# A change to a kernel

A Trainium2 kernel in Tile. Each change is traced through the code before it is run; then its result is given, and at the end why.

## The inputs

From the reference program:

~~~python
D_MODEL = 1024
BATCH = 1
SEQ = 256
DEPTH = 1
CHUNK = 64
Q_BLOCK = 128
MLA_HEADS = 8
Q_LORA = 384
KV_LORA = 256
NOPE_DIM = 64
ROPE_DIM = 32
V_DIM = 64
ROPE_THETA = 10000.0
POOL_WIDTH = 512
POOL_WINDOWS = (2, 4, 8, 16)
N_POOL_GROUPS = len(POOL_WINDOWS)
POOL_GROUP_DIM = POOL_WIDTH // N_POOL_GROUPS
MEM_LEN = 256
MEM_HEADS = 4
MEM_HEAD_DIM = D_MODEL // MEM_HEADS
N_GROUPS = 4
EXPERTS_PER_GROUP = 8
N_EXPERTS = N_GROUPS * EXPERTS_PER_GROUP
EXPERT_FF = 256
TOP_K = 2
EPS = 1e-6
IN_SPLITS = tuple(int(v) for v in np.cumsum([Q_LORA, KV_LORA, ROPE_DIM, POOL_WIDTH, D_MODEL]))
IN_COLS = Q_LORA + KV_LORA + ROPE_DIM + POOL_WIDTH + 2 * D_MODEL
DEPTH_2 = 2
GRID_W = 64
HEAD_DIM = 64
A_Q_HEADS = 8
A_KV_HEADS = 2
A_GROUP = A_Q_HEADS // A_KV_HEADS
B_HEADS = 4
B_V_DIM = 2 * HEAD_DIM
A_WIDTH = A_Q_HEADS * HEAD_DIM
B_WIDTH = B_HEADS * B_V_DIM
A_Q_COLS = A_Q_HEADS * HEAD_DIM
A_KV_COLS = A_KV_HEADS * HEAD_DIM
B_QK_COLS = 2 * B_HEADS * HEAD_DIM
N_BRANCH = 2
def setup_inputs(seed=0):
    out = dict(first_inputs(seed))
    for name, value in second_inputs(seed + 1).items():
        if name != "x":
            out[name + "_2"] = value
    return out
def setup_inputs(seed=0):
    import zlib
    import numpy as np
    out = dict(_drawn_inputs(seed))
    spreads = {}
    factors = {'mix_norm_g': 4.214,
     'q_norm_g': 8.0,
     'kv_norm_g': 7.362,
     'xattn_norm_g': 8.0,
     'mem_norm_g': 7.152,
     'b_router_group': 8.0,
     'b_router_expert': 4.045,
     'final_norm_g': 3.037,
     'ada_b_2': 4.83,
     'norm_g_2': 7.346,
     'qk_g_2': 8.0,
     'lam_p_2': 3.19,
     'subln_g_2': 38.707,
     'b_gate_2': 51.074,
     'final_g_2': 8.304}
    for name, (base, spread) in spreads.items():
        noise = np.random.default_rng([zlib.crc32(name.encode()), seed]).standard_normal(out[name].shape)
        drawn = base * np.exp(spread * noise) if base else spread * noise
        out[name] = __import__('jax').numpy.asarray(drawn.astype(out[name].dtype))
    for name, factor in factors.items():
        out[name] = (out[name] * factor).astype(out[name].dtype)
    return out
~~~

## The kernel

This version passes the check below. Parts that the changes do not touch are left out, as marked.

~~~python
import math
from contextlib import ExitStack
import numpy as np
import concourse.bass as bass
import concourse.tile as tile
from concourse import mybir
from concourse.bass import ds
F32 = mybir.dt.float32
F32R = mybir.dt.float32r
I32 = mybir.dt.int32
AF = mybir.ActivationFunctionType
ALU = mybir.AluOpType
AX = mybir.AxisListType
PSUM = bass.MemoryType.PSUM
P = 128
D = 1024
S = 256
NT = 2
KD = D // P
EPS = 1e-6
NEG = -1.0e30
FF = 2816
FB = 256
NFB = FF // FB
DEPTH2 = 2
CAP = 32
MIX_S4 = 9
MOE_URG = 300
MOE_R0 = 2
MOE_WX = 3
MOE_SP = 2
MOE_T = 0
MOE_WP = 2
# ... lines 34 to 40 stand in the diff
N_RAW = 4
N_HI = 8
LAG = 2
def _constants():
    c = {}
    p = np.arange(P)
    c["ident"] = np.eye(P, dtype=np.float32)
    c["ones"] = np.ones((P, P), np.float32)
    tri = (p[:, None] < p[None, :]).astype(np.float32)
    iota = np.broadcast_to(np.arange(CAP, dtype=np.float32), (P, CAP))
    down = np.broadcast_to(np.arange(8, 0, -1, dtype=np.float32), (P, 8))
    blk = np.zeros((P, NGRP, 32), np.float32)
    for j in range(NGRP):
        blk[p, j, EPG * j + p // CAP] = 1.0
    c["moe"] = np.concatenate([tri, iota, blk.reshape(P, -1), down], axis=1)
    mq = np.zeros((2, S), np.float32)
    mk = np.zeros((2, S), np.float32)
    mq[0, 0:64] = 1.0
    mk[0, 64:] = NEG
# ... lines 60 to 64 left out
    for g, w in enumerate((2, 4, 8, 16)):
# ... lines 66 to 89 left out
def _kp(w):
    k, n = w.shape
    return w.reshape(k // P, P, n).transpose(1, 0, 2).reshape(P, -1)
# ... lines 93 to 123 left out
COL_OFF, NCOL = _offsets([(n, _COLW[n]) for n, _ in _COLS])
ROW_OFF, NROW = _offsets([(n, w) for n, w, _ in _ROWS])
ROW_W = {n: w for n, w, _ in _ROWS}
class Piece:
    __slots__ = ("key", "kind", "n", "src", "off", "raw", "hi", "lo", "tag", "t_load", "t_hi", "place")
    def __init__(self, key, kind, n, src):
        self.key, self.kind, self.n, self.src = key, kind, n, src
        self.off = self.raw = self.hi = self.lo = self.tag = None
        self.t_load = self.t_hi = -LAG
    def half(self, i):
        if self.tag is None and len(self.place[0]) == 2:
            return self.place[0][i]
        raw = self.place[0][0] if self.tag is None else self.raw
        return raw[:, i * 512:(i + 1) * 512]
class Stream:
    def __init__(self, K, order):
        self.K = K
        self.rec = order is None
        self.order = [] if order is None else order
        self.pos = self.i_dma = self.i_hi = self.i_lo = self.clock = 0
        self.live = {"raw": 0, "hi": 0, "lo": 0}
        self.cap = {"raw": N_RAW, "hi": N_HI, "lo": N_HI}
        self.hold = math.inf
        self.extra = []
        self.deferred = []
        self.ada_done = {}
    def _load(self, p, tag):
        K = self.K
        p.tag, p.t_load = tag, self.clock
        if tag is None:
            p.place = self.extra.pop(0)
            n = PIECE // len(p.place[0])
            for i, x in enumerate(p.place[0]):
                K.nc.sync.dma_start(x, K.piece_ap(p)[:, i * n:(i + 1) * n])
        else:
            self.live[tag] += 1
            p.raw = K.wpool.tile([P, PIECE], F32, name="w", tag=tag, bufs=self.cap[tag])
            K.nc.sync.dma_start(p.raw[:, : p.n], K.piece_ap(p))
    @staticmethod
    def _halves(p):
        return [slice(c, min(c + 512, p.n)) for c in range(0, p.n, 512)]
    def _hi(self, p):
        K = self.K
        self.live["hi"] += 1
        p.t_hi = self.clock
        p.hi = K.wpool.tile([P, PIECE], F32R, name="whi", tag="hi", bufs=N_HI)
        for sl in self._halves(p):
            K.nc.scalar.activation(p.hi[:, sl], p.raw[:, sl], AF.Copy)
    def _lo(self, p):
        K = self.K
        self.live["lo"] += 1
        p.lo = K.wpool.tile([P, PIECE], F32R, name="wlo", tag="lo", bufs=N_HI)
        for sl in self._halves(p):
            K.nc.vector.tensor_sub(p.lo[:, sl], p.raw[:, sl], p.hi[:, sl].bitcast(F32))
        self.live[p.tag] -= 1
        p.raw = None
    def pump(self, upto=-1, raw=N_RAW):
        if self.rec:
            return
        order, live, cap = self.order, self.live, dict(self.cap, raw=raw)
        moved = True
        while moved:
            moved = False
            while self.i_lo < self.i_hi:
                p = order[self.i_lo]
                must = self.i_lo <= upto
                if self.i_lo >= self.hold and p.kind != "R" and not must:
                    break
                if p.kind == "S":
                    if live["lo"] >= cap["lo"] or not must and self.clock - p.t_hi < LAG:
                        break
                    self._lo(p)
                elif p.kind == "A":
                    if not must and self.clock - p.t_load < LAG:
                        break
                    self._ada(p)
                self.i_lo += 1
                moved = True
            while self.i_hi < self.i_dma:
                p = order[self.i_hi]
                if p.kind == "S":
                    if self.i_hi >= self.hold and self.i_hi > upto:
                        break
                    if live["hi"] >= cap["hi"] or live["lo"] >= cap["lo"] or self.i_hi > upto and self.clock - p.t_load < LAG:
                        break
                    self._hi(p)
                self.i_hi += 1
                moved = True
            while self.i_dma < len(order):
# ... lines 213 to 219 stand in the diff
                moved = True
    def hold_after(self, n):
        if not self.rec:
            at = [i for i, p in enumerate(self.order) if i >= self.pos and p.kind == "S"]
            self.hold = at[n] if n < len(at) else math.inf
    def _run_deferred(self, force=None):
        keep = []
        for due, name, fn in self.deferred:
            if due <= self.clock or name == force:
                fn()
            else:
                keep.append((due, name, fn))
        self.deferred = keep
    def get(self, key, kind, n, src):
        self.clock += 1
        if self.rec:
            p = Piece(key, kind, n, src)
            self.order.append(p)
            self._load(p, "raw")
            if kind == "S":
                self._hi(p)
                self._lo(p)
            return p
        while self.order[self.pos].kind == "A":
            self.pump(self.pos)
            self.pos += 1
        p = self.order[self.pos]
        assert p.key == key, (p.key, key)
        self.pump(self.pos)
        self._run_deferred()
        assert p.kind == "R" or p.lo is not None
        self.pos += 1
        return p
    def done(self, *ps):
        for p in ps:
            if p.kind == "S":
                self.live["hi"] -= 1
                self.live["lo"] -= 1
            elif p.tag is not None:
                self.live[p.tag] -= 1
            elif p.place[1]:
                self.extra.append(p.place)
            p.raw = p.hi = p.lo = None
        self.pump()
    def _ada(self, p):
        _, l, m, i = p.key
        self.K.ada_piece(l, m, i, p.raw)
        self.live[p.tag] -= 1
        p.raw = None
        if i == KD - 1:
            self.deferred.append((self.clock + 2, (l, m), lambda: self.K.ada_finish(l, m)))
    def ada_need(self, l, m):
        if (l, m) not in self.ada_done:
            if self.rec:
                self.order.append(Piece(("need", l, m), "N", 0, None))
                for i in range(KD):
                    p = Piece(("ada", l, m, i), "A", PIECE, None)
                    self._load(p, "raw")
                    self._ada(p)
            else:
                at = next((i for i, p in enumerate(self.order) if p.key == ("ada", l, m, KD - 1)))
                if self.i_lo <= at:
                    self.pump(at)
            self._run_deferred((l, m))
        return self.ada_done[(l, m)]
def _ada_src(l, m, i):
    return lambda inp: inp["ada_w_2"][l][i * P:(i + 1) * P, m * D:(m + 1) * D]
def plan(order):
    seq = [p for p in order if p.kind != "N"]
    need = {}
    n = 0
    for p in order:
        if p.kind == "N":
# ... lines 293 to 295 left out
    first = next(i for i, p in enumerate(seq) if p.key[0] == "ffn")
    moe = next(i for i, p in enumerate(seq) if p.kind == "R")
    vecs = sorted(need)
    at = []
    early = vecs[:ADA_EARLY]
    k = 0
    tot = KD * len(early)
    for l, m in early:
        for i in range(KD):
            at.append((8 + (moe - 16 - 8) * (k + 1) / tot, (l, m, i)))
# ... lines 306 to 308 left out
    tot = KD * len(late)
    k = 0
    for l, m in late:
        for i in range(KD):
            at.append((first + 12 + (end - first - 12) * (k + 1) / tot, (l, m, i)))
            k += 1
    cap = len(seq)
    for i in reversed(range(len(at))):
        l, m, q = at[i][1]
        cap = min(cap, need[(l, m)] - 8 - (KD - 1 - q), at[i][0])
        at[i] = (cap, at[i][1])
    out = []
    j = 0
    for i, p in enumerate(seq):
        while j < len(at) and at[j][0] <= i:
            l, m, q = at[j][1]
            out.append(Piece(("ada", l, m, q), "A", PIECE, _ada_src(l, m, q)))
            j += 1
        out.append(Piece(p.key, p.kind, p.n, p.src))
# ... lines 328 to 330 left out
class Kernel:
    def __init__(self, ctx, tc, aps, order, stop=None):
# ... lines 333 to 336 left out
        self.wpool = e(tc.tile_pool(name="wpool", bufs=1))
        self.psum = e(tc.tile_pool(name="psum", bufs=1, space=PSUM))
        self._tags = {}
        self.S = Stream(self, order)
# ... lines 341 to 344 left out
    def piece_ap(self, p):
        if self.S.rec:
            return self.a["w"][0: P * p.n].rearrange("(p n) -> p n", p=P)
        if p.kind == "R":
            return self.a["wm"][p.off][:, : p.n]
        return self.a["w"][p.off: p.off + P * p.n].rearrange("(p n) -> p n", p=P)
    def ct(self, shape, dt=F32, name="c", tag=None, bufs=1):
        return self.cpool.tile(shape, dt, name=name, tag=tag or name, bufs=bufs)
    def ps(self, tag, name="ps"):
        bufs = {"acc": 4, "mm": 2, "tr": 2}[tag]
        return self.psum.tile([P, 512], F32, name=name, tag=tag, bufs=bufs)
    def load(self, dst, src):
        self.tc.keep_in_program_order(self.nc.scalar.dma_start(dst, src))
    def row(self, dst, name, off=0, n=None, pin=True):
        n = ROW_W[name] if n is None else n
# ... lines 360 to 365 left out
    def mm3(self, out, xh, xl, wh, wl, start, stop):
        mm = self.nc.tensor.matmul
        mm(out, lhsT=xh, rhs=wh, start=start, stop=False)
        mm(out, lhsT=xh, rhs=wl, start=False, stop=False)
        mm(out, lhsT=xl, rhs=wh, start=False, stop=stop)
# ... lines 371 to 393 left out
    def ss(self, dst, src, scale=1.0):
        junk = self.ct([P, 512], mybir.dt.bfloat16, name="junk")
# ... lines 396 to 406 left out
    def split_T(self, hi, lo, src, gain=None):
        A, V = self.nc.scalar, self.nc.vector
        if gain is None:
            A.activation(hi, src, AF.Copy)
            V.tensor_sub(lo, src, hi.bitcast(F32))
        else:
            A.activation(hi, src, AF.Identity, scale=gain)
            V.scalar_tensor_tensor(lo, src, gain, hi.bitcast(F32), op0=ALU.mult, op1=ALU.subtract)
    def transpose_split(self, hi, lo, src, kts, t, k0=0):
        for b in range(0, kts, 4):
# ... lines 417 to 421 left out
            sl = (slice(None), slice(k0 + b, k0 + b + n), slice(t * P, (t + 1) * P))
            self.split_T(hi[sl], lo[sl], ov)
    def defer(self, n, fn):
        self._later.append([n, fn])
    def tick(self):
        due = []
        for x in self._later:
            x[0] -= 1
            if x[0] <= 0:
                due.append(x)
# ... lines 432 to 438 left out
    def dense(self, name, hi, lo, kt, width, src, evac, cb=512, tag="acc", outer=None, mid=None, pre=None, post=None):
# ... lines 440 to 442 left out
        else:
            groups = [([b], b == 0 and mid is not None or b == nb - 1 and post is not None) for b in range(nb)]
        for gi, (blocks, out) in enumerate(groups):
            last = gi == len(groups) - 1
            parts = []
            for b in blocks:
                n = min(cb, width - b * cb)
                per = min(kt, PIECE // n)
                parts += [(b, n, g, min(per, kt - g)) for g in range(0, kt, per)]
            got, outs = {}, {}
            steps = [(t, q) for t in range(NT) for q in parts] if out else [(t, q) for q in parts for t in range(NT)]
            for si, (t, (b, n, g, gn)) in enumerate(steps):
                if (b, g) not in got:
                    sl = (g * P, (g + gn) * P, b * cb, b * cb + n)
                    got[b, g] = self.S.get((name, b, g), "S", gn * n,
                                           lambda inp, sl=sl: _kp(src(inp)[sl[0]:sl[1], sl[2]:sl[3]]))
# ... lines 459 to 462 left out
                for k in range(gn):
                    sk = (slice(None), g + k, slice(t * P, (t + 1) * P))
                    self.mm3(o, hi[sk], lo[sk], p.hi[:, k * n:(k + 1) * n], p.lo[:, k * n:(k + 1) * n],
                             g + k == 0, g + k == kt - 1)
                if last and post is not None and si == len(steps) - 1:
                    post(0)
                if g + gn == kt:
                    evac(t, b, o)
                    if pre is not None:
                        pre(t, b)
                if t == 1:
                    self.S.done(p)
                if gi == 0 and mid is not None and t == 0 and (b, n, g, gn) == parts[-1]:
# ... lines 476 to 480 left out
    def run(self, gen):
        for _ in gen:
# ... lines 483 to 494 left out
    def ada_piece(self, l, m, i, raw):
        V = self.nc.vector
        if i == 0:
            self.ada_acc = self.ct([P, D], name="adaacc", bufs=2)
        acc = self.ada_acc
        c = self.c_act[:, i:i + 1]
        for sl in (slice(0, 512), slice(512, D)):
            if i == 0:
                V.tensor_scalar(acc[:, sl], raw[:, sl], c, None, op0=ALU.mult)
            else:
                V.scalar_tensor_tensor(acc[:, sl], raw[:, sl], c, acc[:, sl], op0=ALU.mult, op1=ALU.add)
        self.ada_accs[(l, m)] = acc
    def ada_finish(self, l, m):
        nc = self.nc
        acc = self.ada_accs.pop((l, m))
        if m % 3 == 2:
            r = self.ct([P, D], name="growt", tag="grow", bufs=3)
            self.row(r, "ada_b", (l * 9 + m) * D, D)
            for h in range(2):
                o = self.ps("tr")
                nc.tensor.matmul(o, lhsT=self.ones, rhs=acc[:, h * 512:(h + 1) * 512], start=True, stop=True)
                nc.vector.tensor_add(r[:, h * 512:(h + 1) * 512], r[:, h * 512:(h + 1) * 512], o)
        else:
            r = self.ct([P, KD], name="acolt", tag="acol", bufs=6)
            o = self.ps("tr")
            for k in range(KD):
                nc.tensor.matmul(o[:, k: k + 1], lhsT=acc[:, k * P:(k + 1) * P], rhs=self.ones[:, 0:1],
                                 start=True, stop=True)
            nc.vector.tensor_add(r, o[:, :KD], self.gcol("ada_b", (l * 9 + m) * 8, 8))
# ... lines 524 to 526 left out
        self.S.ada_done[(l, m)] = r
    def xs_tile(self, dt=F32, name="xs"):
        return self.cpool.tile([P, D], dt, name=name, tag="xs", bufs=2)
    def gain_row(self, name, pin=True):
        r = self.ct([P, D], name="growt", tag="grow", bufs=3)
        self.row(r, name, pin=pin)
        return r
    def build(self):
# ... lines 535 to 537 left out
        self.h = [self.ct([P, D], name=f"h{t}") for t in range(NT)]
        self.cst = self.ct([P, 256], name="cst")
        self.ident, self.ones = self.cst[:, 0:128], self.cst[:, 128:256]
        self.cols = self.ct([P, NCOL], name="cols")
        self.xh = self.ct([P, KD, S], F32R, name="xh")
        self.xl = self.ct([P, KD, S], F32R, name="xl")
        self.ada_accs = {}
        self.c_act = self.ct([P, 8], name="c_act")
# ... lines 546 to 549 left out
        self.S.pump(raw=2)
# ... lines 551 to 553 left out
        self.S.pump()
# ... lines 555 to 559 left out
        for f in (self.mixer, self.cross_moe, self.block2):
            norm = f(norm)
            if self.stop == f.__name__ or norm is None:
                break
        self.flush()
        if norm is not None and not isinstance(norm, NormOut):
# ... lines 566 to 569 left out
    def mixer(self, nrm):
# ... lines 571 to 573 left out
        with self.phase("mix1") as pool:
            def s4(shape, dt=F32, name="s4"):
                return pool.tile(shape, dt, name=name, tag="s4", bufs=12)
            def pt(shape, name="pt"):
                return pool.tile(shape, F32, name=name, tag="pt", bufs=4)
            kvrow = pt([P, 256], "kvrow")
            qrow = pt([P, 384], "qrow")
            self.row(kvrow, "kv_norm_g")
            self.row(qrow, "q_norm_g")
            pos = self.ct([P, 2], I32, name="pos")
            invf = self.ct([P, 16], name="invf")
            self.load(pos, a["pos"])
            self.load(invf, a["invf"])
            cs = self.ct([P, 2, 2, 16], name="cs")
            rs = nrm.rs
            def tables():
                posf = self.small(2)
                V.tensor_copy(posf, pos)
                ang = self.ct([P, 2, 16], name="ang")
                for t in range(NT):
                    V.tensor_scalar(ang[:, t], invf, posf[:, t: t + 1], None, op0=ALU.mult)
                kk = self.ct([P, 2, 16], name="kk")
# ... lines 596 to 615 left out
            kvT = [s4([P, 2, S], F32R, name="kvT") for _ in range(2)]
            qnT = [s4([P, 3, S], F32R, name="qnT") for _ in range(2)]
# ... lines 618 to 633 left out
            self.run(self.dense("w_kv", self.xh, self.xl, 8, 288, lambda i: w_in(i)[:, 384:672], kvz_ev, cb=288,
                                mid=lambda: nrm.post(1)))
            tables()
            self.run(self.dense("w_q", self.xh, self.xl, 8, 384, lambda i: w_in(i)[:, 0:384], qz_ev, cb=384))
            kc = [s4([P, 8, 96], name="kc") for _ in range(2)]
# ... lines 639 to 652 left out
            pw = pt([P, 4, P], "pw")
# ... lines 654 to 658 left out
            for t in range(NT):
                kr = kvz[:, t, 256:288].unsqueeze(1)
                o = self.ct([P, 2, 1, 16], name="ro", bufs=2)
                rope(kr, t, 1, o[:, 0], o[:, 1])
                V.tensor_copy(kc[t][:, :, 64:96], kr.to_broadcast([P, 8, 32]))
            self.run(self.dense("w_u", self.xh, self.xl, 8, 512, lambda i: w_in(i)[:, 672:1184], u_ev))
            self.flush()
            self.run(self.dense("kv_up", kvT[0], kvT[1], 2, 1024, lambda i: i["w_kv_up"][0], kv_ev))
            qc = [s4([P, 8, 96], name="qc") for _ in range(2)]
            def q_ev(t, b, o):
                V.tensor_scalar(qc[t][:, 4 * b:4 * b + 4, :], o.rearrange("p (h c) -> p h c", h=4), rq[t], None, op0=ALU.mult)
                tmp = pt([P, 2, 4, 16])
# ... lines 671 to 673 left out
            for gp in range(2):
                o = self.ps("acc")
# ... lines 676 to 681 left out
            ga = [s4([P, D], name=f"ga{t}") for t in range(NT)]
            gb = [s4([P, D], name=f"gb{t}") for t in range(NT)]
# ... lines 684 to 694 left out
            poolT = [s4([P, 4, S], F32R, name="poolT") for _ in range(2)]
            def pool_y():
                for gp in range(2):
                    o = self.ps("acc")
# ... lines 699 to 705 left out
            self._filler = [
                self.dense("w_gb", self.xh, self.xl, 8, 1024, lambda i: w_in(i)[:, 2208:3232], gate_ev(gb)),
                self.dense("w_pb", poolT[0], poolT[1], 4, 1024, lambda i: i["w_pool_branch"][0], pb_ev),
                self.dense("w_ga", self.xh, self.xl, 8, 1024, lambda i: w_in(i)[:, 1184:2208], gate_ev(ga)),
# ... lines 710 to 714 left out
            def head_T(half):
                for src, m in ((qc, 0), (kc, 1)):
                    x = s4([98, 4, S], name="qkT")
                    qkT.append(x)
# ... lines 719 to 729 left out
            def scores(hp):
# ... lines 731 to 741 left out
                p0, p1 = pt([P, 2, P], "p0"), pt([P, 2, S], "p1")
# ... lines 743 to 750 left out
            def values(hp, p0, p1, rc):
                pTs = []
                for jj in range(2):
                    o = self.ps("tr")
                    self.tr(o[:, 0:P], p0[:, jj])
                    self.tr(o[:, P:2 * P], p1[:, jj, 0:P])
                    self.tr(o[:, 2 * P:3 * P], p1[:, jj, P:S])
                    pT = pt([P, 3, P], "pT")
                    if jj == 0:
                        V.tensor_copy(pT, o[:, : 3 * P].rearrange("p (j c) -> p j c", j=3))
                    else:
                        A.activation(pT, o[:, : 3 * P].rearrange("p (j c) -> p j c", j=3), AF.Copy)
                    pTs.append(pT)
                self.fill(1)
                ov = self.ps("tr")
                for jj in range(2):
                    hd = 2 * hp + jj
                    pT = pTs[jj]
                    T.matmul(ov[:, jj * 128: jj * 128 + 64], lhsT=pT[:, 0], rhs=vv[:, 0, hd], start=True, stop=True)
                    T.matmul(ov[:, jj * 128 + 64: jj * 128 + 128], lhsT=pT[:, 1], rhs=vv[:, 0, hd], start=True, stop=False)
                    T.matmul(ov[:, jj * 128 + 64: jj * 128 + 128], lhsT=pT[:, 2], rhs=vv[:, 1, hd], start=False, stop=True)
                rv = rc.rearrange("p (t j) -> p j t", t=2).unsqueeze(3).to_broadcast([P, 2, 2, 64])
                V.tensor_tensor(OO[:, :, 2 * hp:2 * hp + 2, :].rearrange("p t j d -> p j t d"),
                                ov[:, :256].rearrange("p (j t d) -> p j t d", j=2, t=2), rv, op=ALU.mult)
# ... lines 775 to 777 left out
            for hp in range(4):
# ... lines 779 to 782 left out
                values(hp, *p)
                self.fill(2)
            OT = [s4([P, 4, S], F32R, name="OT") for _ in range(2)]
# ... lines 786 to 792 left out
            yT = lambda t: self.transpose_split(self.xh, self.xl, ga[t], KD, t)
            self.run(self.dense("w_ab", OT[0], OT[1], 4, 1024, lambda i: i["w_attn_branch"][0], ab_ev, outer=2, post=yT))
            nxt = NormGain(self, "xattn_norm_g")
            self.run(self.dense("w_mo", self.xh, self.xl, 8, 1024, lambda i: i["w_mix_out"][0], self.res_ev(0.5),
# ... lines 797 to 799 left out
    def res_ev(self, f):
        def ev(t, b, o):
            d = self.h[t][:, b * 512:(b + 1) * 512]
            self.nc.vector.scalar_tensor_tensor(d, o, f, d, op0=ALU.mult, op1=ALU.add)
        return ev
# ... lines 805 to 807 left out
    def cross(self, nrm, pool):
        nc, a = self.nc, self.a
        A, V, T = nc.scalar, nc.vector, nc.tensor
        def s8(shape, dt=F32, name="s8"):
            return pool.tile(shape, dt, name=name, tag="s8", bufs=6)
        def pt(shape, name="pt"):
            return pool.tile(shape, F32, name=name, tag="pt", bufs=5)
        mem = s8([P, 2, D], name="mem")
# ... lines 816 to 818 left out
        mT = [s8([P, KD, S], F32R, name="mT") for _ in range(2)]
        mrs = [None, None]
        rs = nrm.rs
        mkT = s8([P, KD, S], name="mkT")
        mv = s8([P, 2, D], name="mv")
        def mem_T(t):
# ... lines 825 to 828 left out
            mrs[t] = self.rstd(st, D)
            self.defer(1, lambda: self.transpose_split(mT[0], mT[1], mem[:, t], KD, t))
# ... lines 831 to 835 left out
        def T_ev(dst, r, blk):
            def f(t, b, o):
                k = pt([P, 512], "zT")
# ... lines 839 to 845 left out
        qT = s8([P, KD, S], name="qT")
        def proj(b):
            sl = slice(b * 512, (b + 1) * 512)
            sv = slice(D + b * 512, D + (b + 1) * 512)
            return [
                self.dense(f"w_xq{b}", self.xh, self.xl, 8, 512, lambda i: i["w_xq"][0][:, sl], T_ev(qT, rs, b),
# ... lines 852 to 862 left out
        OO = s8([P, 2, 4, S], name="OO")
        def scores(hp, t):
# ... lines 865 to 873 left out
            p = pt([P, 2, S], "p")
            for u in range(2):
                A.activation(p[:, u], sc[:, u * S:(u + 1) * S], AF.Exp, bias=mx[:, u:u + 1], scale=SC,
                             accum_out=mx[:, 2 + u:3 + u])
            rc = self.small(2, "rc")
            V.reciprocal(rc, mx[:, 2:4])
            return p, rc
        def values(hp, t, p, rc):
            o = self.ps("tr")
            for u in range(2):
                for k in range(2):
                    self.tr(o[:, (2 * u + k) * P:(2 * u + k + 1) * P], p[:, u, k * P:(k + 1) * P])
            pT = pt([P, 2, 2, P], "pT")
            V.tensor_copy(pT, o.rearrange("p (u k c) -> p u k c", u=2, k=2))
            self.fill(1)
            ov = self.ps("tr")
            for u in range(2):
                hd = 2 * hp + u
                for k in range(2):
                    T.matmul(ov[:, u * S:(u + 1) * S], lhsT=pT[:, u, k], rhs=mv[:, k, hd * S:(hd + 1) * S],
                             start=(k == 0), stop=(k == 1))
# ... lines 895 to 900 stand in the diff
        self.load(nxt.cst, a["moe"])
        self.load(nxt.wr, a["w_router"].rearrange("(k p) n -> p k n", p=P))
        self.row(nxt.br, "b_router")
        self.fill(2)
        for t in range(NT):
            p = scores(0, t)
            self.fill(2)
            values(0, t, *p)
# ... lines 909 to 930 stand in the diff
            for k in range(4):
                self.tr(o[:, k * P:(k + 1) * P], src[:, (4 * hp + k) * P:(4 * hp + k + 1) * P])
            sl = (slice(None), slice(4 * hp, 4 * hp + 4), slice(t * P, (t + 1) * P))
# ... lines 934 to 959 stand in the diff
    def moe(self, nrm, pool):
        nc, a, S_ = self.nc, self.a, self.S
        A, V, T = nc.scalar, nc.vector, nc.tensor
        E = 32
        if True:
            def one(shape, dt=F32, name="m", bufs=1):
                return pool.tile(shape, dt, name=name, tag=name, bufs=bufs)
            def x8(shape, dt=F32, name="x8"):
                return pool.tile(shape, dt, name=name, tag="s8", bufs=6)
            def pt(shape, name):
                return pool.tile(shape, F32, name=name, tag="pt", bufs=5)
            cst, wr, br = nrm.cst, nrm.wr, nrm.br
# ... lines 972 to 986 stand in the diff
            A.activation(onr, self.ones, AF.Copy)
            xn, rs = nrm.xs, nrm.rs
            G = x8([P, 2, E, CAP], F32R, name="G")
            cw = one([P, 2, E + 1], name="cw")
            cwo = one([P, 2, E], name="cwo")
            msk = one([P, 2, E], F32R, name="msk")
            rts = [one([P, 128], name="rt", bufs=2) for _ in range(NT)]
            def route(t):
                lgo = self.ps("mm")
                for b in range(2):
                    o = self.ps("tr")
                    for k in range(4):
                        kt = 4 * b + k
                        self.tr(o[:, k * P:(k + 1) * P], xn[t][:, kt * P:(kt + 1) * P])
                    A.activation(xnT[:, 4 * b:4 * b + 4, t * P:(t + 1) * P], o.rearrange("p (k c) -> p k c", k=4), AF.Copy)
                for k in range(KD):
                    T.matmul(lgo[:, :36], lhsT=xnT[:, k, t * P:(t + 1) * P], rhs=wr[:, k], start=(k == 0), stop=(k == KD - 1))
                w = rts[t]
                lg, sel, ex = w[:, 0:36], w[:, 36:44], w[:, 44:76].rearrange("p (g e) -> p g e", g=4)
# ... lines 1006 to 1016 left out
                V.tensor_tensor(ex, lg[:, 4:36].rearrange("p (g e) -> p g e", g=4),
                                ohg.unsqueeze(2).to_broadcast([P, 4, 8]), op=ALU.mult)
                V.tensor_reduce(sel, ex.rearrange("p g e -> p e g"), axis=AX.X, op=ALU.add)
# ... lines 1020 to 1036 left out
            hi = [self.xh.rearrange("p k s -> p (k s)")[:, t * D:(t + 1) * D] for t in range(NT)]
            lo = [self.xl.rearrange("p k s -> p (k s)")[:, t * D:(t + 1) * D] for t in range(NT)]
# ... lines 1039 to 1049 left out
            def split(t, b):
                sl = slice(b * 512, (b + 1) * 512)
                A.activation(hi[t][:, sl], xn[t][:, sl], AF.Copy)
                V.tensor_sub(lo[t][:, sl], xn[t][:, sl], hi[t][:, sl].bitcast(F32))
            for _ in range(MOE_R0):
# ... lines 1055 to 1080 left out
            def gather(q):
                x = x8([P, KD, 2 * P], name="xg")
                xg.append(x)
                es, gs = slice(8 * q, 8 * q + 8), slice(q * 256, (q + 1) * 256)
# ... lines 1085 to 1087 left out
                def mm(o, k2, t):
                    for kk in range(2):
                        c = (2 * k2 + kk) * P
                        ok = o[:, kk * 256:(kk + 1) * 256]
                        T.matmul(ok, lhsT=hi[t][:, c:c + P], rhs=Gr[:, t, gs], start=(t == 0 and kk == 0), stop=False)
                        T.matmul(ok, lhsT=lo[t][:, c:c + P], rhs=Gr[:, t, gs], start=False, stop=(t == 1 and kk == 1))
# ... lines 1094 to 1100 left out
                if q == 0:
                    o = [self.ps("acc", "xg") for _ in range(4)]
# ... lines 1103 to 1122 left out
            def slot_weights(q):
# ... lines 1124 to 1129 left out
                js = slice(2 * q, 2 * q + 2)
# ... lines 1131 to 1136 left out
            GT = x8([P, NGRP, S], F32R, name="GT")
# ... lines 1138 to 1143 left out
            acc = [[self.ps("acc", f"macc{t}{b}") for b in range(2)] for t in range(NT)]
            def combine(j, yh, yl, bs=(0, 1)):
                for b in bs:
                    for t in range(NT):
                        for i, y in enumerate((yh, yl)):
                            T.matmul(acc[t][b], lhsT=GT[:, j, t * P:(t + 1) * P], rhs=y[:, b * 512:(b + 1) * 512],
                                     start=(j == 0 and i == 0), stop=(j == NGRP - 1 and i == 1))
            def src(j, h, kind, k, b=0):
                def f(i):
                    out = []
                    for e in range(EPG * j + 2 * h, EPG * j + 2 * h + 2):
                        if kind == "gu":
                            out += [i["w_exp_gate"][0, e][k * P:(k + 1) * P], i["w_exp_up"][0, e][k * P:(k + 1) * P]]
                        else:
                            out.append(i["w_exp_down"][0, e][k * P:(k + 1) * P, b * 512:(b + 1) * 512])
# ... lines 1159 to 1161 left out
            for j in range(NGRP):
                gu = self.ps("mm")
                for k in range(KD):
                    for h in range(2):
                        p = S_.get(("gu", j, k, h), "R", PIECE, src(j, h, "gu", k))
                        for e in (2 * h, 2 * h + 1):
                            c = (j % 2) * P + e * CAP
                            T.matmul(gu[e * CAP:(e + 1) * CAP, :], lhsT=xg[j // 2][:, k, c:c + CAP],
                                     rhs=p.half(e % 2), start=(k == 0), stop=(k == KD - 1),
                                     tile_position=(0, e * CAP))
                        S_.done(p)
# ... lines 1173 to 1178 left out
                si = pt([P, FB], name="si")
                A.activation(si, gu[:, :FB], AF.Silu, scale=rss[:, j:j + 1])
                hid = pt([P, FB], name="hid")
# ... lines 1182 to 1187 left out
                hT = pt([P, 2, P], name="hT")
# ... lines 1189 to 1192 left out
                else:
                    y = x8([P, 2, D], F32R, name="y")
# ... lines 1195 to 1198 left out
                if j == NGRP - 1:
                    S_.hold_after(MOE_SP)
                for b in range(2):
                    for k, h in ((0, 0), (0, 1), (1, 0), (1, 1)):
                        p = S_.get(("dn", j, k, b, h), "R", PIECE, src(j, h, "dn", k, b))
# ... lines 1204 to 1207 left out
                        S_.done(p)
                    sl = slice(b * 512, (b + 1) * 512)
                    with self.tc.high_priority(MOE_URG if j == NGRP - 1 else 0):
                        A.activation(yh[:, sl], ys[b], AF.Copy)
                        V.tensor_sub(yl[:, sl], ys[b], yh[:, sl].bitcast(F32))
                        if j == NGRP - 1:
                            combine(j, yh, yl, (b,))
                            for t in range(NT):
                                self.res_ev(1.0)(t, b, acc[t][b])
                                fin.pre(t, b)
                if j == OVF_AT:
                    overflow()
            S_.hold = math.inf
            with self.tc.issue_after(fin.last[MOE_T][0]), self.tc.issue_after(fin.last[MOE_T][1]):
                S_.pump()
# ... lines 1223 to 1229 left out
    def overflow(self, xnT, cwo, rs, cnti, pool):
# ... lines 1231 to 1234 left out
        w = [pool.tile([P, 512], F32, name="wo", tag="pt", bufs=5) for _ in range(2)]
        si, hid, hT = (pool.tile([P, FB], F32, name=x, tag="pt", bufs=5) for x in ("si", "hid", "hT"))
        wc = pool.tile([P, 1], F32, name="wc")
        gu, tp = self.ps("mm"), self.ps("tr")
        with self.tc.If(n > CAP):
            with self.tc.For_i(0, NGRP, 1) as j:
                for e in range(EPG):
                    sl = slice((e % 2) * 512, (e % 2 + 1) * 512)
# ... lines 1243 to 1246 left out
                    for t in range(NT):
                        for k in range(KD):
                            if k % 2 == 0:
                                load(k // 2)
                            T.matmul(gu, lhsT=xnT[:, k, t * P:(t + 1) * P], rhs=w[k % 2], start=(k == 0),
                                     stop=(k == KD - 1))
# ... lines 1253 to 1258 left out
                        for b in range(2):
# ... lines 1260 to 1263 left out
                            self.res_ev(1.0)(t, b, gu)
    def res_gate(self, t, b, o, row, f):
        V = self.nc.vector
        tmp = self.ct([P, 512], name="rg", tag="xf", bufs=2)
        sl = slice(b * 512, (b + 1) * 512)
# ... lines 1269 to 1283 left out
    def ffn(self, l, w, nrm, nxt):
        nc, S_ = self.nc, self.S
        A, V, T = nc.scalar, nc.vector, nc.tensor
        with self.phase(f"ffn{l}{w}") as pool:
            i3 = 2 * w
            def gu_src(i):
                def f(inp):
                    sl = slice(i * FB, (i + 1) * FB)
                    return np.concatenate([inp["ffn_wg_2"][l, w][:, sl], inp["ffn_wu_2"][l, w][:, sl]], axis=1)
                return f
            acc = [[self.ps("acc", f"facc{t}{b}") for b in range(2)] for t in range(NT)]
            prod = {}
            def gu_part(o, t, q, p):
                for k in range(2):
                    kt = 2 * q + k
                    sl = (slice(None), kt, slice(t * P, (t + 1) * P))
                    self.mm3(o, self.xh[sl], self.xl[sl], p.hi[:, k * 512:(k + 1) * 512],
                             p.lo[:, k * 512:(k + 1) * 512], kt == 0, kt == KD - 1)
# ... lines 1302 to 1308 left out
            def tp(i, t):
# ... lines 1310 to 1313 left out
                hi = pool.tile([P, 2, P], F32R, name="hTh", tag="hTh", bufs=4)
                lo = pool.tile([P, 2, P], F32R, name="hTl", tag="hTl", bufs=4)
                self.split_T(hi, lo, o[:, :256].rearrange("p (k c) -> p k c", k=2))
                hT[(i, t)] = (hi, lo)
            def down(i, t, ps):
                hi, lo = hT.pop((i, t))
                for k in range(2):
                    for b in range(2):
                        sl = slice(b * 512, (b + 1) * 512)
                        self.mm3(acc[t][b], hi[:, k], lo[:, k], ps[k].hi[:, sl], ps[k].lo[:, sl],
                                 i == 0 and k == 0, i == NFB - 1 and k == 1)
            def dn_get(i):
                return [S_.get(("dn2", l, w, i, k), "S", PIECE,
                               lambda inp, k=k: inp["ffn_wd_2"][l, w][i * FB + k * P:i * FB + (k + 1) * P])
                        for k in range(2)]
            def gu_get(i, q):
                return S_.get(("ffn", l, w, i, q), "S", PIECE, lambda inp: _kp(gu_src(i)(inp)[q * 256:(q + 1) * 256]))
            got, o = {}, {}
            for t in range(NT):
                for i in range(2):
                    o[i, t] = self.ps("mm")
                    for q in range(4):
# ... lines 1336 to 1338 left out
                        if t == 1:
                            S_.done(got[i, q])
# ... lines 1341 to 1349 left out
            S_.done(*p)
            for i in range(2, NFB - 1):
                o = [self.ps("mm") for _ in range(NT)]
                for q in range(4):
# ... lines 1354 to 1358 left out
                    S_.done(p)
# ... lines 1360 to 1363 left out
                S_.done(*p)
            i = NFB - 1
            ps = [gu_get(i, q) for q in range(4)]
            def last(t):
                o = self.ps("mm")
                for q in range(4):
                    gu_part(o, t, q, ps[q])
                    if t == 1:
                        S_.done(ps[q])
# ... lines 1373 to 1380 left out
            row = S_.ada_need(l, 3 * i3 + 2)
            def fin(t):
                for b in range(2):
                    self.res_gate(t, b, acc[t][b], row, 0.5)
# ... lines 1385 to 1388 left out
            S_.done(*p0)
            tp(i, 1)
            down(i, 1, p1)
            S_.done(*p1)
# ... lines 1393 to 1395 left out
    def mix2(self, l, nrm, nxt):
        nc, a, S_ = self.nc, self.a, self.S
        A, V, T = nc.scalar, nc.vector, nc.tensor
        lam_init = 0.8 - 0.6 * float(np.exp(-0.3 * l))
        with self.phase(f"mix2{l}") as pool:
            def s4(shape, dt=F32, name="s4"):
                return pool.tile(shape, dt, name=name, tag="s4", bufs=MIX_S4)
            def pt(shape, name="pt"):
                return pool.tile(shape, F32, name=name, tag="pt", bufs=MIX_PT)
# ... lines 1405 to 1409 left out
            dist = pt([P, 512], "dist")
# ... lines 1411 to 1413 left out
            lp = pt([P, 256], "lp")
# ... lines 1415 to 1422 left out
            def tables():
# ... lines 1424 to 1427 left out
                neg = pt([P, 128], "neg")
# ... lines 1429 to 1435 left out
                lt = pt([P, 2, 64], "lt")
# ... lines 1437 to 1450 left out
            def d_ev(t, b, o):
                z = pt([P, 512], "z")
                A.activation(z, o, AF.Copy, scale=1.0 if b else SC)
                to_T(kdT if b else qdT, z, t)
            self.run(self.dense(("qkd", l), self.xh, self.xl, 8, 1024, lambda i: w_in(i)[:, 768:1792], d_ev, outer=2,
# ... lines 1456 to 1461 left out
            st = [one([P, 4, 10], name="st10", bufs=2) for _ in range(NT)]
            def rope(out, o, n, t, j):
                ov = o.rearrange("p (h a u b) -> p h a u b", h=n, a=2, u=2)
                tmp = pt([P, n * 64], "rtmp")
# ... lines 1466 to 1473 left out
                sq = pt([P, n * 64], "sq")
# ... lines 1475 to 1478 left out
            def qa_ev(t, b, o):
                z = pt([P, 512], "zqa")
                rope(z, o, 8, t, 0)
                to_T(qaT, z, t)
            def ka_ev(t, b, o):
                A.activation(va[:, t], o[:, 128:256], AF.Copy)
                z = pt([P, 128], "zka")
# ... lines 1486 to 1489 left out
                kd2 = pt([P, 2, 2, 64], "kdup")
# ... lines 1491 to 1494 left out
            ga = [s4([P, D], name=f"ga{t}") for t in range(NT)]
            gb = [s4([P, D], name=f"gb{t}") for t in range(NT)]
# ... lines 1497 to 1515 left out
            self._filler = [
                self.dense(("vd", l), self.xh, self.xl, 8, 512, lambda i: w_in(i)[:, 1792:2304], vd_ev),
                self.dense(("qa", l), self.xh, self.xl, 8, 512, lambda i: w_in(i)[:, 0:512], qa_ev),
                self.dense(("ka", l), self.xh, self.xl, 8, 256, lambda i: w_in(i)[:, 512:768], ka_ev, cb=256),
                self.dense(("gb", l), self.xh, self.xl, 8, 1024, lambda i: wg(i)[:, 1024:], gate_ev(gb, 1024)),
            ]
            Od = s4([P, 2, 512], name="Od")
            st4 = [one([P, 4, 4], name="st4", bufs=2) for _ in range(NT)]
            def scores(mm, bias=None):
                o = [self.ps("mm").rearrange("p (m s) -> p m s", m=2) for _ in range(2)]
# ... lines 1526 to 1534 left out
            def pT_of(p):
# ... lines 1536 to 1539 left out
                pT = pt([P, 2, 2, P], "pT")
                A.activation(pT, o.rearrange("p (u k c) -> p u k c", u=2, k=2), AF.Copy)
                return pT
            def unit_d(t, j):
# ... lines 1544 to 1550 left out
                p = [pt([P, 2, S], "p") for _ in range(2)]
# ... lines 1552 to 1586 left out
            def unit_a(t, g):
# ... lines 1588 to 1595 left out
                p = [pt([P, 2, S], "p") for _ in range(2)]
# ... lines 1597 to 1616 left out
            def run_units(units, n):
                pend = []
                for g in units:
# ... lines 1620 to 1627 left out
                    pend.append(g)
                for x in pend:
                    for _ in x:
# ... lines 1631 to 1634 left out
            ybT = [s4([P, 4, S], F32R, name="ybT") for _ in range(2)]
            for t in range(NT):
                sub_norm(t)
            self._filler += [
                self.dense(("bb", l), ybT[0], ybT[1], 4, 1024, lambda i: i["w_bb_2"][l], b_ev),
                self.dense(("ga", l), self.xh, self.xl, 8, 1024, lambda i: wg(i)[:, :1024], gate_ev(ga, 0)),
            ]
            Oa = s4([P, 2, 512], name="Oa")
            yaT = [s4([P, 4, S], F32R, name="yaT") for _ in range(2)]
            run_units([unit_a(t, g) for t in range(NT) for g in range(2)], 3)
            self.fill_all()
            yT = lambda t: self.transpose_split(self.xh, self.xl, ga[t], KD, t)
            self.run(self.dense(("ba", l), yaT[0], yaT[1], 4, 1024, lambda i: i["w_ba_2"][l], a_ev, outer=2, post=yT))
            row = S_.ada_need(l, 5)
# ... lines 1649 to 1651 left out
            self.run(self.dense(("wo", l), self.xh, self.xl, 8, 1024, lambda i: i["w_o_2"][l], o_ev, outer=2,
# ... lines 1653 to 1671 left out
        sl = slice(b * 512, (b + 1) * 512)
# ... lines 1673 to 1681 left out
class NormFirst(NormGain):
# ... lines 1683 to 1694 left out
    def post(self, t):
        K = self.K
        for b in range(2):
            o = K.ps("tr")
            for k in range(4):
                kt = 4 * b + k
                K.tr(o[:, k * P:(k + 1) * P], K.h[t][:, kt * P:(kt + 1) * P])
            xf = K.ct([P, 4, P], name="xf", tag="xf", bufs=2)
# ... lines 1703 to 1727 left out
class NormMod:
# ... lines 1729 to 1746 left out
    def post(self, t):
# ... lines 1748 to 1752 left out
        for b in range(2):
            o = K.ps("tr")
            for k in range(4):
                kt = 4 * b + k
                K.tr(o[:, k * P:(k + 1) * P], xs[:, kt * P:(kt + 1) * P])
            xf = K.ct([P, 4, P], name="xf", tag="xf", bufs=2)
            for k in range(4):
                kt = 4 * b + k
# ... lines 1761 to 1765 left out
            hi = K.xh[:, 4 * b:4 * b + 4, t * P:(t + 1) * P]
            lo = K.xl[:, 4 * b:4 * b + 4, t * P:(t + 1) * P]
# ... lines 1768 to 1782 left out
        sl = slice(b * 512, (b + 1) * 512)
# ... lines 1784 to 1842 left out
def kernel(**inputs):
    from concourse.bass_utils import run_bass_kernel_spmd
    _, order, _ = _build(None)
# ... lines 1846 to 1848 left out
~~~

## The check

Each version is built for the chip and then run in the instruction-level simulator with its race detector on. The run must end, and the outputs must be finite and agree with the reference within bounds. A version can fail by a data race, a semaphore race, a deadlock, NaN or inf, wrong values, a read of memory that it has not written, or a refusal by the build. The simulator fills memory that was never written with NaN and refuses most reads of bytes that still belong to an earlier tile. Tile gives a tile its slot at its first write; tiles of one tag take their slots in the order in which the code first writes them, while other ready work may be reordered; a deadlock over slots is found when the kernel is built.

## Change 1, to the kernel above

~~~diff
--- before.py
+++ after.py
@@ -34,7 +34,7 @@
 MOE_RP = 100
 MIX_PT = 6
 URGENT = 30
-OVF_AT = 0
+OVF_AT = 1
 NGRP = 8
 EPG = 4
 PIECE = 1024
@@ -213,7 +213,9 @@
                 p = order[self.i_dma]
                 tags = ["raw", "hi", "lo"] if p.kind == "R" and self.i_lo >= self.i_dma else ["raw"]
                 tag = next((x for x in tags if live[x] < cap[x]), None)
-                if tag is None and not (p.kind == "R" and self.extra):
+                if p.kind == "R" and self.extra:
+                    tag = None
+                elif tag is None:
                     break
                 self._load(p, tag)
                 self.i_dma += 1
@@ -895,6 +897,14 @@
             V.tensor_tensor(OO[:, t, 2 * hp:2 * hp + 2], ov.rearrange("p (u c) -> p u c", u=2),
                             rc.unsqueeze(2).to_broadcast([P, 2, S]), op=ALU.mult)
         nxt = NormGain(self, "ffn_norm_g")
+        ex = self.S.extra
+        ex += [([self.ct([P, D], name="adaacc", bufs=2)], True) for _ in range(2)]
+        xf = [self.ct([P, 4, P], name="xf", bufs=2) for _ in range(2)]
+        ex.append(([x.rearrange("p k c -> p (k c)") for x in xf], True))
+        ex += [([self.ct([P, D], name="wgrow", tag="grow", bufs=3)], False) for _ in range(2)]
+        def more(reuse):
+            w = s8([P, 2, PIECE], name="w")
+            self.S.extra += [([w[:, i]], reuse) for i in range(2)]
         n = 128 + CAP + 256 + 8
         m = self.ct([P, n + KD * 36 + 36], name="mcst")
         nxt.cst, nxt.wr, nxt.br = m[:, :n], m[:, n:n + KD * 36].rearrange("p (k n) -> p k n", k=KD), m[:, n + KD * 36:n + KD * 36 + 36]
@@ -909,22 +919,21 @@
             self.fill(1)
         self.fill_all()
         self.flush()
+        more(True)
+        more(False)
         wo = {}
-        def xo_get(q, b):
-            wo[q, b] = self.S.get(("w_xo", q, b), "S", PIECE,
-                                  lambda i: _kp(i["w_xo"][0][q * 256:(q + 1) * 256, b * 512:(b + 1) * 512]))
-        def part(t, b, kh, o):
-            for q in (2 * kh, 2 * kh + 1):
-                if t == 0:
-                    xo_get(q, b)
-                p = wo[q, b]
-                for k in range(2):
-                    kt = 2 * q + k
-                    sk = (slice(None), kt, slice(t * P, (t + 1) * P))
-                    sl = slice(k * 512, (k + 1) * 512)
-                    self.mm3(o, self.xh[sk], self.xl[sk], p.hi[:, sl], p.lo[:, sl], kt == 0, kt == KD - 1)
-                if t == 1:
-                    self.S.done(p)
+        def part(t, b, q, o):
+            if (q, b) not in wo:
+                wo[q, b] = self.S.get(("w_xo", q, b), "S", PIECE,
+                                      lambda i: _kp(i["w_xo"][0][q * 256:(q + 1) * 256, b * 512:(b + 1) * 512]))
+            p = wo[q, b]
+            for k in range(2):
+                kt = 2 * q + k
+                sk = (slice(None), kt, slice(t * P, (t + 1) * P))
+                sl = slice(k * 512, (k + 1) * 512)
+                self.mm3(o, self.xh[sk], self.xl[sk], p.hi[:, sl], p.lo[:, sl], kt == 0, kt == KD - 1)
+            if t == 1:
+                self.S.done(p)
         def oT(hp, t):
             o = self.ps("tr")
             src = OO[:, t].rearrange("p h c -> p (h c)")
@@ -934,26 +943,32 @@
             self.split_T(self.xh[sl], self.xl[sl], o.rearrange("p (k c) -> p k c", k=4))
         p = scores(1, 0)
         oT(0, 0)
-        acc = [self.ps("acc", "xo") for _ in range(2)]
-        for b in range(2):
-            part(0, b, 0, acc[b])
+        oT(0, 1)
+        acc = [[self.ps("acc", "xo") for _ in range(2)] for _ in range(NT)]
+        for q in range(2):
+            for t in range(NT):
+                part(t, 0, q, acc[t][0])
         values(1, 0, *p)
         p = scores(1, 1)
+        more(False)
         oT(1, 0)
-        oT(0, 1)
+        for q in range(2):
+            for t in range(NT):
+                part(t, 1, q, acc[t][1])
+        values(1, 1, *p)
         for b in range(2):
-            part(0, b, 1, acc[b])
-            self.res_ev(1.0)(0, b, acc[b])
+            for q in (2, 3):
+                part(0, b, q, acc[0][b])
+            self.res_ev(1.0)(0, b, acc[0][b])
             nxt.pre(0, b)
-        values(1, 1, *p)
-        oT(1, 1)
+            if b == 0:
+                oT(1, 1)
         def tail():
             for b in range(2):
-                o = self.ps("acc", "xo")
-                for kh in range(2):
-                    part(1, b, kh, o)
+                for q in (2, 3):
+                    part(1, b, q, acc[1][b])
                     yield
-                self.res_ev(1.0)(1, b, o)
+                self.res_ev(1.0)(1, b, acc[1][b])
                 nxt.pre(1, b)
         nxt.tail = tail()
         return nxt
@@ -972,15 +987,8 @@
             tri, iota = cst[:, 0:128], cst[:, 128:128 + CAP]
             down = cst[:, 128 + CAP + 256:]
             blk = cst[:, 128 + CAP:128 + CAP + 256].rearrange("p (j e) -> p j e", j=NGRP)
-            xf = [self.ct([P, 4, P], name="xf", bufs=2) for _ in range(2)]
-            ws = [x8([P, 2, PIECE], name="w") for _ in range(MOE_WX)]
             xnT = x8([P, KD, S], name="xnT")
-            ex = [([self.ct([P, D], name="adaacc", bufs=2)], True) for _ in range(2)]
-            ex.append(([x.rearrange("p k c -> p (k c)") for x in xf], True))
-            ex += [([self.ct([P, D], name="wgrow", tag="grow", bufs=3)], False) for _ in range(2)]
-            ex += [([w[:, i]], n == 0) for n, w in enumerate(ws) for i in range(2)]
-            ex += [([pt([P, 512], "wpt") for _ in range(2)], False) for _ in range(MOE_WP)]
-            S_.extra += ex
+            S_.extra += [([pt([P, 512], "wpt") for _ in range(2)], False) for _ in range(MOE_WP)]
             S_.pump()
             trr, onr = one([P, P], F32R, name="trr"), one([P, P], F32R, name="onr")
             A.activation(trr, tri, AF.Copy)
~~~

### Trace

1. The diff, in order.
   - `OVF_AT` 0 to 1: `overflow()` is emitted after group j=1, so `xnT` and five `pt` tiles are needed there.
   - `pump`: an R piece takes a place from `extra` before any `raw`/`hi`/`lo` slot.
   - `cross`, after `nxt`: five places (2 `adaacc`, 1 `xf` pair, 2 `grow`) enter `extra` early; `more` adds an `s8` tile as two places.
   - Before `w_xo`: `more(True)`, `more(False)`; `part` now takes one q.
   - Body: four `acc` tiles, new order of `oT`, `part` and `values`; a third `more(False)`; `tail` uses acc[1].
   - `moe`: the old place list goes; only two places of two `pt` tiles each remain, followed by `S_.pump()`.

2. Is every xh/xl block written before `part` reads it? `oT(hp, t)` writes kt 4hp..4hp+3 for row block t. q=0,1 read kt 0..3 for t=0 and 1, after `oT(0,0)` and `oT(0,1)`; both read OO written by `values(0, t)` in the loop above. q=2,3 at t=0 follow `oT(1,0)`, itself after `values(1,0)`. `oT(1,1)` comes after `values(1,1)` and before `tail`, which reads kt 4..7 at t=1. All reads have their writer.

3. PSUM: do the open groups disturb each other? There are four `acc` tiles and the tag has bufs 4, each tile [P,512] fp32, one bank. The Trainium skill says `first_mm` clears the bits of its own bank in the quadrants written, so groups in four banks are independent. Each group starts at kt=0 and stops at kt=7, and its four parts run in the order q=0,1,2,3. `fill_all` ran before. This closes.

4. `w_xo` pieces: (0,0),(1,0) are released at t=1 in the first loop, (0,1),(1,1) in the second. In the b loop (2,0),(3,0),(2,1),(3,1) are fetched by `part(0, b, q, ...)` and not released until `tail`. So four pieces are live at the end of `cross`: live hi = 4, live lo = 4, against caps of 8. `get` can always proceed. The old code released at t=1 only, in `tail`, so it had all eight live and hi and lo full.

5. Do early places starve an ada vector of `adaacc`? R pieces are last in the DMA order, and early ada pieces are spread to at most moe-16, i.e. well over four raw slots ahead. An R load therefore follows their `_ada`. `ada_finish` does not depend on R. No cycle is visible.

6. `s8` slots (6): mem, mT, mT, mkT, mv, qT; OO takes mem's slot, the first two w tiles take mT's, which are free after `fill_all`. The third w comes after `scores(1,1)`, the last read of qT and mkT. First writes follow loads on the sync queue after all S loads, so the waits point backwards. How xg, GT and y then fit depends on lines left out.

7. Which R pieces land in the `pt` places? The order per group j is 16 "gu" pieces (8 k by 2 h), then 8 "dn". Index 0..15 is gu of j=0, 16..23 dn of j=0, 24 the first gu of j=1.
   The last `w_xo` get, (3,1), calls `pump(pos)`. That lowers the S piece, frees its raw, and runs on into R pieces. Places: 5 + 2 + 2 + 2 = 11, all added to `extra` by then and taken first: index 0..10. Then raw, 4 slots: 11..14. Then, once `i_lo` catches up (an R piece simply increments `i_hi` and `i_lo`), `tags` includes hi and lo, one piece per outer trip: `live["hi"]` 4 to 8 gives 15..18, `live["lo"]` 4 to 8 gives 19..22. Nothing is left, `tag is None` breaks.

8. `moe` then adds two places of two `pt` tiles and calls `S_.pump()` at once, with `tail` not yet run. `if p.kind == "R" and self.extra` takes both: index 23 and index 24. Loads are traced here, so these four `pt` tiles are first written before any later `pt` tile of `moe`. The tag has bufs=5, so one slot remains.
   Test on the old code: hi and lo full with eight live pieces, raw gives 0..3, eleven places give 4..14, the `pt` places get 15 and 16. Piece 15 is consumed in gu of j=0, freeing two slots before `si`; three remain for si, hid, hT. That agrees with a passing version.

9. Now j=0 in the new code. After gu, `si = pt([P, FB], name="si")` is written by the Silu activation and takes the fifth slot. `hid = pt([P, FB], name="hid")` follows, and `hT = pt([P, 2, P], name="hT")` after it. Can hid get a slot? si is a plain input to the gated product; the product's lines are left out, but si, gu's Silu half, has no other visible purpose. It stays live until hid is written. The other four slots hold piece 23 (last dn of j=0, read only after hT exists) and piece 24 (gu of j=1, later still). hid waits for si, whose release waits for hid; or for piece 23, whose read waits for hT, which waits for hid. That is a cycle.

10. Could a different count rescue it? Any count that puts both places at index 16 or above leaves one slot at `si`. To escape, the first place must be at index 15 or less, i.e. at least eight fewer loads; raw alone brings the count to 15 with hi and lo unused, and eight slots there are free by step 4. Extra releases from `tail` come after that pump and cannot change the index.

11. `overflow` at j=1: by then pieces 23 and 24 are consumed, so its five `pt` tiles would fit; at j=0 piece 24 would have blocked it. The move of `OVF_AT` covers that use, while si/hid/hT of j=0 come earlier.

12. Forecast: data flow, PSUM groups and `w_xo` slots close. The fault met first is the `pt` tag: four of five slots held by pieces 23 and 24 while si, hid and hT of j=0 need more than one. It is independent of the schedule and is found as a slot deadlock at build; the remaining doubt is the left-out lines around hid.

Verdict before the run: it deadlocks (chance of passing: 27 in 100).

### Result

The version deadlocked.

~~~text
DeadlockException: Deadlock detected!
Tile w_3140 (needed by I-3141, InstDMACopy from kernel.py::161) is waiting for a slot of tag 'lo' of pool 'wpool' (bufs=8); all of that tag's slots are held by w_2733, w_2735, w_2737, w_2739, w_2789, w_2799, w_2867, w_2877.
Tile hid_3115 (needed by I-3116, InstTensorScalarPtr from kernel.py::1190) is waiting for a slot of tag 'pt' of pool 'cross' (bufs=5); all of that tag's slots are held by si_3113, wpt_2759, wpt_2760, wpt_2761, wpt_2762.
Tile w_3128 (needed by I-3129, InstDMACopy from kernel.py::161) is waiting for a slot of tag 'hi' of pool 'wpool' (bufs=8); all of that tag's slots are held by w_2727, w_2729, w_2731, w_2787, w_2797, w_2865, w_2875, w_3111.
Tile w_3213 (needed by I-3214, InstDMACopy from kernel.py::161) is waiting for a slot of tag 'raw' of pool 'wpool' (bufs=4); all of that tag's slots are held by w_3095, w_3099, w_3103, w_3107.
If the tiles on a line above must be live at the same time, raise bufs= for their tag or give some of them another tag.
  line 1854, in kernel: nc, order, consts = _build(plan(order))
  line 1830, in _build: with tile.TileContext(nc) as tc, ExitStack() as ctx:
~~~

## Trying a fix

Step 9 found this fault. wpt_2759 to wpt_2762 are the two places of pieces 23 and 24; with si_3113 they fill all five `pt` slots, so hid_3115 waits. One place instead of two leaves three slots for `si`, `hid` and `hT`.

~~~diff
--- before.py
+++ after.py
@@ -31,5 +31,5 @@
 MOE_SP = 2
 MOE_T = 0
-MOE_WP = 2
+MOE_WP = 1
 MOE_RP = 100
 MIX_PT = 6
~~~

Piece 23 then holds two `pt` slots until the last down matmul of j=0, and three remain for `si`, `hid` and `hT`, as in the passing kernel. Piece 24 goes to a wpool slot that `tail` frees. All five slots are free for `overflow` after j=1. The risk is the `s8` tag: `xnT` now lives through j=1, and left-out lines decide how `xg` and `y` fit. Chance of passing: 70 in 100.

The patched version passed the check.

The run confirms the cure for the check (the patched version was not run on a chip): with one place, three slots stay free at `si`, and the feared `s8` shortage did not appear. It gives up one of the two borrowed `pt` places, so piece 24 loads later. A larger `bufs` for `pt` in `cross`, `moe` and `overflow` could keep both, if space allows; no run tried that.

## Why change 1 failed

The rule is in the code and the message: a slot of tag `pt` frees only after its tile's last use, and a place marked `False` holds its tiles until its piece is consumed. In the passing kernel eight live `w_xo` pieces filled `hi` and `lo`, so by step 8 only the place of piece 16 was still held at `si`. The change leaves four of them live, so eight more R pieces load before the `pt` places are taken, and these move from indices 15 and 16 to 23 and 24. Taking places before `raw` does not alter that sum: four raw slots and eleven places hold 15 pieces in either order.

On a chip. The build stops while the instructions are being ordered, so no program exists and nothing reaches a chip.

The trace in hindsight. The forecast was right and by the real cause. Steps 7 to 9 decided it, and the run of the patched version agrees.

Step 5 is false in "R pieces are last in the DMA order": the "S" pieces of `ffn` follow them. Step 6 repeats it in "after all S loads"; only the loads up to `w_xo` precede. Neither touches the finding. Step 7 is false in "one piece per outer trip": after a load, one trip moves `i_hi` and the next moves `i_lo`, so it is one piece per two trips; the count stands.

Step 9 rested on left-out lines for how `hid` uses `si`; the message settles that `hid` waits while `si` holds a slot. Step 6 left open how xg, GT and y fit; the patched version was built and passed, so they fit there. The trace named no second fault, and none showed.

To carry over. When a change alters how many slots a prefetcher finds free, or its choice among them, recount which piece lands in each borrowed tile, and check that the piece is consumed before the compute tiles of the same tag need more slots than remain.
